# A change to a kernel

A Trainium2 kernel in raw Bass. Each change is traced through the code before it is run; then its result is given, and at the end why.

## The inputs

From the reference program:

~~~python
D_MODEL = 1024
BATCH = 1
SEQ = 1024
DEPTH = 1
HEAD_DIM = 64
N_Q_HEADS = 8
N_KV_HEADS = 2
Q_PER_KV = N_Q_HEADS // N_KV_HEADS
ATTN_WIDTH = N_Q_HEADS * HEAD_DIM
KV_WIDTH = N_KV_HEADS * HEAD_DIM
WINDOW = 128
ATTN_BLOCK = WINDOW
CONV_WIDTH = D_MODEL // 2
CONV_KERNEL = 31
MIX_WIDTH = ATTN_WIDTH + CONV_WIDTH
IN_WIDTH = ATTN_WIDTH + 2 * KV_WIDTH + 2 * CONV_WIDTH
N_EXPERTS = 32
TOP_K = 4
D_EXPERT = D_MODEL
SWIGLU_LIMIT = 7.0
SWIGLU_ALPHA = 1.702
EXPERT_BLOCK = 128
RMS_EPS = 1e-5
LN_EPS = 1e-5
kernel_name = "hymba_conformer_swa_sink_moe"
_drawn_inputs = setup_inputs
def setup_inputs(seed: int = 0) -> dict:
    key = jax.random.key(seed)
    ks = jax.random.split(key, 24)
    f32 = jnp.float32
    def nrm(k, shape, scale):
        return jax.random.normal(k, shape, f32) * scale
    L = DEPTH
    return {
        "x": nrm(ks[0], (BATCH, SEQ, D_MODEL), 1.0),
        "g_mix": 1.0 + nrm(ks[1], (L, D_MODEL), 0.02),
        "w_in": nrm(ks[2], (L, D_MODEL, IN_WIDTH), D_MODEL ** -0.5),
        "b_in": nrm(ks[3], (L, IN_WIDTH), 0.02),
        "sinks": nrm(ks[4], (L, N_Q_HEADS), 0.5),
        "w_dw": nrm(ks[5], (L, CONV_KERNEL, CONV_WIDTH), CONV_KERNEL ** -0.5),
        "b_dw": nrm(ks[6], (L, CONV_WIDTH), 0.02),
        "ln_g": 1.0 + nrm(ks[7], (L, CONV_WIDTH), 0.02),
        "ln_b": nrm(ks[8], (L, CONV_WIDTH), 0.02),
        "g_attn_out": 1.0 + nrm(ks[9], (L, ATTN_WIDTH), 0.02),
        "g_conv_out": 1.0 + nrm(ks[10], (L, CONV_WIDTH), 0.02),
        "w_out": nrm(ks[11], (L, MIX_WIDTH, D_MODEL), MIX_WIDTH ** -0.5),
        "b_out": nrm(ks[12], (L, D_MODEL), 0.02),
        "g_ffn": 1.0 + nrm(ks[13], (L, D_MODEL), 0.02),
        "w_router": nrm(ks[14], (L, D_MODEL, N_EXPERTS), D_MODEL ** -0.5),
        "b_router": nrm(ks[15], (L, N_EXPERTS), 0.01),
        "w1": nrm(ks[16], (L, N_EXPERTS, D_MODEL, 2 * D_EXPERT), D_MODEL ** -0.5),
        "b1": nrm(ks[17], (L, N_EXPERTS, 2 * D_EXPERT), 0.02),
        "w2": nrm(ks[18], (L, N_EXPERTS, D_EXPERT, D_MODEL), D_EXPERT ** -0.5),
        "b2": nrm(ks[19], (L, N_EXPERTS, D_MODEL), 0.02),
        "g_final": 1.0 + nrm(ks[20], (D_MODEL,), 0.02),
    }
def setup_inputs(seed=0):
    import zlib
    import numpy as np
    out = dict(_drawn_inputs(seed))
    spreads = {}
    factors = {'sinks': 4.76, 'b_router': 2.713, 'b1': 6.849, 'b2': 7.955, 'g_final': 2.95}
    for name, (base, spread) in spreads.items():
        noise = np.random.default_rng([zlib.crc32(name.encode()), seed]).standard_normal(out[name].shape)
        drawn = base * np.exp(spread * noise) if base else spread * noise
        out[name] = __import__('jax').numpy.asarray(drawn.astype(out[name].dtype))
    for name, factor in factors.items():
        out[name] = (out[name] * factor).astype(out[name].dtype)
    return out
~~~

## The kernel

This version passes the check below. Parts that the changes do not touch are left out, as marked.

~~~python
import concourse.bass as bass
from concourse import mybir
from contextlib import ExitStack
F32 = mybir.dt.float32
F16 = mybir.dt.float16
BF16 = mybir.dt.bfloat16
U32 = mybir.dt.uint32
I32 = mybir.dt.int32
ALU = mybir.AluOpType
ACT = mybir.ActivationFunctionType
AXX = mybir.AxisListType.X
P = 128
SEQ = 1024
D = 1024
T = SEQ // P
KC = D // P
HEADS, KV, HD = 8, 2, 64
GROUP = HEADS // KV
CW = 512
CT = CW // P
TAPS = 31
NE, TOPK = 32, 4
HALF = 512
UNIT = KC * HALF
KV_UNIT = KC * 256
RING = 3
MIX_UNITS = 6
W1_UNITS, W2_UNITS = 4, 2
ITEM_UNITS = W1_UNITS + W2_UNITS
ITEM_ROWS = 256
WIDTHS = (64, 96, 128, 160, 192, 224, 256)
ITEMS = NE + SEQ * TOPK // ITEM_ROWS
# ... lines 33 to 39 stand in the diff
EPS = 1e-5
SCORE_SCALE = HD ** -0.5
OUT_SCALE = X_SCALE * D ** 0.5
PARAMS = {}
_at = 0
# ... lines 45 to 51 left out
for _name, _n in (("ident", P), ("before", P), ("ones", P), ("iota", NE), ("base", NE),
                  ("token", T), ("item_e", ITEMS), ("item_row", ITEMS), ("eye", NE), ("extra", EXTRA), ("e", 1), ("e_row", 1), ("power", 1),
# ... lines 54 to 57 left out
def hymba_layer_kernel(nc, x, w_units, w_kv, params, rows, b_v, b_router, w_router, b1, b2, consts, table0, zeros, out):
    h_rows = nc.dram_tensor("h_rows", (SEQ + SPARE, D), F32, kind="Internal").ap()
    y_rows = nc.dram_tensor("y_rows", (SEQ + SPARE, D), F32, kind="Internal").ap()
    table = nc.dram_tensor("slot_table", (NE * SEQ, 2), U32, kind="Internal").ap()
    ctx = ExitStack()
    with ctx:
        def sem(name):
            return ctx.enter_context(nc.semaphore(name))
        raw = ctx.enter_context(nc.sbuf_tensor("raw", [P, RING, UNIT], F32))
        whi = ctx.enter_context(nc.sbuf_tensor("whi", [P, RING, UNIT], F16))
        wlo = ctx.enter_context(nc.sbuf_tensor("wlo", [P, RING, UNIT], F16))
        KB = 256
        arena = ctx.enter_context(nc.sbuf_tensor("arena", [P, 111 * KB + 192], F32))
        ps = ctx.enter_context(nc.psum_tensor("ps", [P, 8, HALF], F32))
# ... lines 72 to 84 left out
        A, B, C, DD, G, E, K = 0, 32 * KB, 56 * KB, 65 * KB, 81 * KB, 93 * KB, 101 * KB
# ... lines 86 to 118 left out
        y_sb = view(A + 24 * KB, (2, D))
# ... lines 120 to 122 left out
        l_top = view(C + 4 * KB, (KC, NE))
        l_low = view(C + 5 * KB, (KC, NE))
        l_add = view(C + 6 * KB, (KC, NE))
        glu = view(DD, (2, ITEM_ROWS))
        lin = view(DD + 2 * KB, (2, ITEM_ROWS))
# ... lines 128 to 130 left out
        idx_all = view(DD + 10 * KB, (ITEMS, 2, 2), U32)
        idx_g = view(DD + 11 * KB, (2, 2), U32)
        idx_s = view(DD + 11 * KB + 4, (2, 2), U32)
# ... lines 134 to 180 left out
        itm = view(B, (4, ITEMS))
        mt, rr, t1 = (view(B + KB + 64 * i, (EXTRA,)) for i in range(3))
        items = view(DD + 12 * KB, (4, ITEMS), I32)
        W_LAST = 3 * ITEMS
        raw_full = [sem(f"raw_full{s}") for s in range(RING)]
        hi_done, lo_dve, lo_pool, raw_scaled = sem("hi_done"), sem("lo_dve"), sem("lo_pool"), sem("raw_scaled_pool")
        c_in, g_in, xin = sem("consts_loaded"), sem("g_mix_loaded"), [sem("x_loaded0"), sem("x_loaded1")]
        step_pool, step_dve = sem("waits_passed_pool"), sem("waits_passed_dve")
        setup, eps_p = sem("setup_pool"), sem("eps_added")
        setup_d = sem("setup_dve")
        x_sq, x_rs, x_nd, x_tr, u_hd, u_ld = (sem(n) for n in ("x_squared", "x_rstd", "x_normed", "x_transposed", "u_hi_done", "u_lo_done"))
        proj, ev_a, ev_d = sem("proj_done"), sem("proj_read_act"), sem("proj_read_dve")
        tap_d = sem("taps_done")
        mean_pe, sub_d, vsq_a, var_pe, ve_d, root_a, rstd_d = (sem(n) for n in ("mean_done", "centred", "centred_squared", "var_done", "var_copied", "root_done", "rstd_done"))
        y_d, sgm_a, z_p, s_d, csq_a, ms_pe, mse_d, m_d, mhi_a, mlo_p = (sem(n) for n in (
            "ln_scaled", "swish_sigmoid", "ln_affine", "swish_done", "branch_squared", "meansq_done", "meansq_copied", "branch_normed", "mix_hi_done", "mix_lo_done"))
        sc_pe, mx_d, nm_d, dsk_d, exp_a, den_d, rden_d, pn_p, pt_pe, pta, ptd, ot_pe, og_a = (sem(n) for n in (
            "scores_done", "row_max", "neg_max", "sink_shift", "exp_done", "denominator", "rden", "probs_normed", "probs_transposed", "prob_t_act", "prob_t_dve", "heads_done", "heads_read"))
        r_in, xr_in, xb_p, out_pe, x2_d, x2sq, rs2_p, h_d, h_st, tr_pe, hth, htl = (sem(n) for n in (
            "route_consts", "xr_loaded", "xb_done", "out_done", "x2_done", "x2_squared", "x2_rstd", "h_done", "h_stored", "h_transposed", "ht_hi_done", "ht_lo_done"))
        xr_s = [sem(f"xr_loaded{i}") for i in range(4)]
        rt_pe, ra, ea, gt_pe, rc, gb_pe, acc_d, acc_st, scat = (sem(n) for n in (
            "router_done", "route_step", "gate_exp", "gates_transposed", "gates_t_copied", "gate_bias_done", "acc_done", "acc_stored", "slots_stored"))
        rb = sem("slot_step")
# ... lines 205 to 211 stand in the diff
        gf_in, f_sq, f_rs, f_d, f_st = (sem(n) for n in ("g_final_loaded", "final_squared", "final_rstd", "final_done", "final_stored"))
        block = ctx.enter_context(nc.Block())
        def unit_cols(u):
            return KV_UNIT if u == 3 else UNIT
        def proj_reader(n):
# ... lines 217 to 220 left out
        def wait_mix_unit_used(e, u):
            e.wait_ge(*((proj, (8, 16, 24, 28)[u]) if u < 4 else (out_pe, 2 * T)))
        def wait_split(e, u):
            e.wait_ge(lo_dve, u + 1)
            e.wait_ge(lo_pool, u + 1)
        def split_hi(e, u, slot, n):
            e.activation(whi[:, slot, 0:n], raw[:, slot, 0:n], ACT.Copy, scale=W_SCALE).then_inc(hi_done, 1)
        def split_lo_pool(e, k, slot, a, b):
            part = raw[:, slot, a:b]
            e.tensor_scalar(part, part, W_SCALE, 0.0, ALU.mult, ALU.add).then_inc(raw_scaled, 1)
            e.wait_ge(raw_scaled, k)
            if not isinstance(k, int):
                after_waits(e)
            e.tensor_tensor(wlo[:, slot, a:b], part, whi[:, slot, a:b], ALU.subtract).then_inc(lo_pool, 1)
        def split_lo(e, slot, a, b, done):
            e.scalar_tensor_tensor(out=wlo[:, slot, a:b], in0=raw[:, slot, a:b], scalar=W_SCALE,
                                   in1=whi[:, slot, a:b], op0=ALU.mult, op1=ALU.subtract).then_inc(done, 1)
        def mixer_split(e, u):
            slot, n = u % RING, unit_cols(u)
            if u >= RING:
                wait_mix_unit_used(e, u - RING)
            if e is act_engine[0]:
                e.wait_ge(raw_full[slot], 16 * (u // RING + 1))
                split_hi(e, u, slot, n)
            else:
                e.wait_ge(hi_done, u + 1)
                cut = DVE_SPLIT * n // UNIT
                if e is dve_engine[0]:
                    split_lo(e, slot, 0, cut, lo_dve)
                else:
                    split_lo_pool(e, u + 1, slot, cut, n)
# ... lines 252 to 272 stand in the diff
            a, b = 0, SEQ
            dst = conv[:, c, a:b]
            w = par["w_dw"]
            e.tensor_scalar(dst, cu[:, c % 2, a:b], w[:, c * TAPS:c * TAPS + 1], par["b_dw"][:, c:c + 1],
                            ALU.mult, ALU.add).then_inc(done, 1)
# ... lines 278 to 282 left out
        def _(e):
# ... lines 284 to 289 left out
            def load_unit(u):
                slot = u % RING
                if u >= RING:
                    wait_split(e, u - RING)
                if u == 3:
                    e.dma_start(raw[:, slot, 0:KV_UNIT], w_kv).then_inc(raw_full[slot], 16)
                else:
                    e.dma_start(raw[:, slot, :], w_units[u - (u > 3)]).then_inc(raw_full[slot], 16)
# ... lines 298 to 328 left out
            def item_weights(i, expert, first=0):
                for v in range(first, ITEM_UNITS):
                    for s in (hi_done, lo_dve, lo_pool):
                        e.wait_ge(s, i * ITEM_UNITS + (MIX_UNITS + v - 2))
                    src = w_units[bass.ds(expert * ITEM_UNITS + (MIX_UNITS - 1 + v), 1)].rearrange("a p n -> p (a n)")
                    e.dma_start(raw[:, v % RING, :], src).then_inc(raw_full[v % RING], 16)
            e.wait_ge(lo_pool, MIX_UNITS)
            e.wait_ge(lo_dve, MIX_UNITS)
            for v in range(2, ITEM_UNITS):
                for s in (hi_done, lo_dve, lo_pool):
                    e.wait_ge(s, MIX_UNITS + v - 2)
                e.dma_start(raw[:, v % RING, :], w_units[MIX_UNITS - 1 + v]).then_inc(raw_full[v % RING], 16)
            with e.Fori(1, NE) as i:
                item_weights(i, i)
            e.wait_ge(items_ready, 1)
            last_item = e.value_load(items_flat[0:1, W_LAST:W_LAST + 1], min_val=NE - 1, max_val=ITEMS - 1)
            with e.If(last_item > NE - 1):
                with e.Fori(NE, last_item + 1) as i:
                    expert = e.value_load(items_flat[0:1, bass.ds(i, 1)], min_val=0, max_val=NE - 1)
# ... lines 348 to 355 stand in the diff
                e.dma_start(fin[:, t % 6, :], y_rows[t * P:(t + 1) * P, :]).then_inc(f_in[t % 6], 16)
                if t >= 2:
                    e.wait_ge(f_d, t - 1)
                    e.dma_start(out[(t - 2) * P:(t - 1) * P, :], fin[:, (t - 2) % 6, :]).then_inc(f_st, 16)
            for t in range(T - 2, T):
# ... lines 361 to 364 left out
        def _(e):
# ... lines 366 to 370 left out
            for t in range(T):
# ... lines 372 to 374 left out
                for k in range(KC):
                    last = e.transpose(ps[:, 2 * (t % 2) + k // 4, (k % 4) * P:(k % 4 + 1) * P],
                                       xn[:, k * P:(k + 1) * P], cs["ident"])
                last.then_inc(x_tr, 1)
            n = 0
            for u in range(4):
                slot = u % RING
                wait_split(e, u)
                for tile in range(4 if u < 3 else 1):
                    for half in range(2):
                        e.wait_ge(u_ld, 4 * (half + 1))
# ... lines 386 to 388 left out
                        for k in range(KC):
                            at = k * wide + tile * P
                            toks = slice(half * HALF, (half + 1) * HALF)
                            last = product(ps[:, 4 + n % 4, :], whi[:, slot, at:at + P], wlo[:, slot, at:at + P],
                                           u_hi[:, k, toks], u_lo[:, k, toks], k == 0, k == KC - 1)
                        last.then_inc(proj, 1)
                        n += 1
            for quad in range(2):
                e.wait_ge(*proj_reader(n - 4))
                for tt in range(4):
                    t = quad * 4 + tt
                    for k in range(KC):
                        at = k * 256 + P
                        toks = slice(t * P, (t + 1) * P)
                        last = product(ps[:, 4 + n % 4, tt * P:(tt + 1) * P], u_hi[:, k, toks], u_lo[:, k, toks],
                                       whi[:, 0, at:at + P], wlo[:, 0, at:at + P], k == 0, k == KC - 1)
                last.then_inc(proj, 1)
                n += 1
            def channel_mean(bank, src, done):
                for j in range(CT):
                    last = e.matmul(ps[:, bank, :], mean_w, src[:, j, :], start=(j == 0), stop=(j == CT - 1))
                last.then_inc(done, 1)
            def scores(n):
# ... lines 412 to 418 left out
                for j in range(GROUP):
# ... lines 420 to 422 left out
                    last = e.matmul(dst, ident_b, band_b[:, lo:2 * P], start=False, stop=True)
                last.then_inc(sc_pe, 1)
            def probs_t(n):
# ... lines 426 to 430 left out
                for kb in range(0 if b else 1, 2):
                    for j in range(GROUP):
                        last = e.transpose(ps[:, 4 + kb, j * P:(j + 1) * P],
                                           prob[:, n % 2, j, kb * P:(kb + 1) * P], cs["ident"])
                last.then_inc(pt_pe, 1)
            def heads_t(n):
# ... lines 437 to 443 left out
                first = 0 if b else 1
                for kb in range(first, 2):
                    last = e.matmul(ps[g * HD:(g + 1) * HD, 6, :], v_sb[:, b - 1 + kb, g * HD:(g + 1) * HD],
                                    prob_t[:, kb, :], start=(kb == first), stop=(kb == 1))
                last.then_inc(ot_pe, 1)
# ... lines 449 to 469 left out
            def out_half(t, half):
                slot = (4 + half) % RING
                if t == 0:
                    wait_split(e, 4 + half)
# ... lines 474 to 478 left out
                for c in range(2 * CT):
                    at = c * HALF
                    last = product(ps[:, 2 * (t % 2) + half, :], mix_hi[:, c, toks], mix_lo[:, c, toks],
                                   whi[:, slot, at:at + HALF], wlo[:, slot, at:at + HALF], c == 0, c == 2 * CT - 1)
                last.then_inc(out_pe, 1)
            def h_t(t):
# ... lines 485 to 490 left out
                for k in range(KC):
                    last = e.transpose(ps[:, 4 + k // 4, (k % 4) * P:(k % 4 + 1) * P],
                                       h_sb[:, t % 2, k * P:(k + 1) * P], cs["ident"])
                last.then_inc(tr_pe, 1)
            def router(t):
# ... lines 496 to 501 left out
                for k in range(KC):
                    last = product(ps[:, 6, 0:NE], ht_hi[:, k, :], ht_lo[:, k, :], wr_hi[:, k, :], wr_lo[:, k, :],
                                   k == 0, k == KC - 1)
                last.then_inc(rt_pe, 1)
# ... lines 506 to 511 left out
            def gate_bias(t, half):
# ... lines 513 to 515 left out
                elif half or t:
                    e.wait_ge(acc_d, 2 * t + half)
# ... lines 518 to 535 left out
            for t in range(T):
                last = e.matmul(ps[0:NE, 6, 2 * P:2 * P + 1], mb[:, t, :], ones_b[:, 0:1], start=(t == 0), stop=(t == T - 1))
            last.then_inc(cnt_pe, 1)
# ... lines 539 to 541 left out
            e.matmul(ps[0:1, 7, 0:4 * ITEMS], cs["ones"][0:NE, 0:1], itm[0:NE, :, :].rearrange("p a b -> p (a b)"),
                     start=True, stop=True).then_inc(row_pe, 1)
            def rows_t(block, banks):
                for k in range(KC):
                    last = e.transpose(ps[:, banks + k // 4, (k % 4) * P:(k % 4 + 1) * P],
                                       xg[:, block, k * P:(k + 1) * P], cs["ident"])
                return last
# ... lines 549 to 556 stand in the diff
            def up(u, width):
                slot, pair = u % RING, 2 * (u % 2)
                for tile in range(4):
                    for k in range(KC):
                        at = k * HALF + tile * P
                        last = product(ps[:, pair + tile // 2, (tile % 2) * ITEM_ROWS:(tile % 2) * ITEM_ROWS + width],
                                       whi[:, slot, at:at + P], wlo[:, slot, at:at + P],
                                       xt_hi[:, k, 0:width], xt_lo[:, k, 0:width], k == 0, k == KC - 1)
                last.then_inc(used, 1)
            def all_up(i, width):
# ... lines 567 to 573 stand in the diff
                    body(widths[0])
                    return
                mid = len(widths) // 2
                with e.If(n <= widths[mid - 1]):
                    by_width(n, widths[:mid], body)
                    e.nop()
# ... lines 580 to 588 stand in the diff
                                   whi[:, slot, at:at + HALF], wlo[:, slot, at:at + HALF], k == 0, k == KC - 1)
                return last
            def item(i, n_last):
                n = e.value_load(items_flat[0:1, bass.ds(i + 2 * ITEMS, 1)], min_val=0, max_val=ITEM_ROWS)
                e.wait_ge(xt_ready, i + 1)
                by_width(n, WIDTHS, lambda w: all_up(i, w))
                if not n_last:
                    n_next = e.value_load(items_flat[0:1, bass.ds(i + (2 * ITEMS + 1), 1)], min_val=0, max_val=ITEM_ROWS)
                    transpose_rows(i, n_next)
# ... lines 598 to 615 stand in the diff
                item(i, False)
            item(last_item, True)
        @block.scalar
        def _(e):
            act_engine[0] = e
            e.wait_ge(c_in, N_CONST_DMAS)
            for t in range(T + 1):
# ... lines 623 to 628 left out
                if t >= 1:
                    e.wait_ge(x_tr, t)
                    src = ps[:, 2 * ((t - 1) % 2):2 * ((t - 1) % 2) + 2, :].rearrange("p a (k c) -> p (a k) c", c=P)
                    e.activation(u_hi[:, :, (t - 1) * P:t * P], src, ACT.Copy).then_inc(u_hd, 1)
                if t in (3, 5, 7):
                    mixer_split(e, (3, 5, 7).index(t))
            for n in range(26):
                e.wait_ge(proj, n + 1)
                bank = ps[:, 4 + n % 4, :]
                half = n % 2
                if n < 16 and n % 4 < 2:
                    gi = n // 4 * 2 + half
                    if gi >= 2:
                        e.wait_ge(ev_d, gi - 1)
                    e.activation(sg[:, gi % 2, :], bank, ACT.Sigmoid, scale=1.0 / Z_SCALE,
# ... lines 644 to 655 left out
            def centred_squares(h):
                for j in range(CT):
# ... lines 658 to 660 left out
                    e.activation(sq[:, j, :], conv[:, j, h * HALF:(h + 1) * HALF], ACT.Square).then_inc(vsq_a, 1)
            def exps(n):
# ... lines 663 to 668 left out
                for j in range(GROUP):
                    src = ps[:, 2 * (n % 2) + j // 2, (j % 2) * 2 * P + lo:(j % 2 + 1) * 2 * P]
# ... lines 671 to 677 left out
            def swish(h):
# ... lines 679 to 684 left out
                for j in range(CT):
                    e.wait_ge(s_d, CT * h + j + 1)
                    e.activation(sq[:, j, :], conv[:, j, h * HALF:(h + 1) * HALF], ACT.Square).then_inc(csq_a, 1)
# ... lines 688 to 692 left out
            def mixed_hi(i):
                h = i % 2
                root(h, 3 + i)
                for j in range(CT):
                    src = conv[:, j, h * HALF:(h + 1) * HALF] if i < 2 else heads[h][:, j, :]
                    e.wait_ge(m_d, CT * i + j + 1)
                    e.activation(mix_hi[:, j + (CT if i < 2 else 0), h * HALF:(h + 1) * HALF], src, ACT.Copy).then_inc(mhi_a, 1)
# ... lines 700 to 739 left out
            for t in range(T + 1):
# ... lines 741 to 744 left out
                    if t >= 2:
                        e.wait_ge(tr_pe, t - 1)
                        e.wait_ge(h_st, 16 * (t - 1))
                    e.activation(h_sb[:, t % 2, :], xr[:, t % 4, :], ACT.Square, accum_out=ss2[:, t:t + 1]).then_inc(x2sq, 1)
                if t >= 1:
# ... lines 750 to 772 stand in the diff
            e.activation(xt_hi[:, :, 0:P], ps[:, 4:6, :].rearrange("p a (k c) -> p (a k) c", c=P), ACT.Copy, scale=X_SCALE).then_inc(xt_hd, 1)
            with e.Fori(0, last_item) as i:
                item(i, False)
            item(last_item, True)
            for t in range(T):
# ... lines 778 to 782 left out
        def _(e):
            dve_engine[0] = e
            e.memset(cu[:, 0, 0:TAPS - 1], 0.0).then_inc(setup_d, 1)
            e.memset(cu[:, 1, 0:TAPS - 1], 0.0).then_inc(setup_d, 1)
            def u_lo_part(t):
                e.wait_ge(u_hd, t + 1)
                src = ps[:, 2 * (t % 2):2 * (t % 2) + 2, :].rearrange("p a (k c) -> p (a k) c", c=P)
                e.tensor_tensor(u_lo[:, :, t * P:(t + 1) * P], src, u_hi[:, :, t * P:(t + 1) * P], ALU.subtract).then_inc(u_ld, 1)
            for t in range(T + 1):
# ... lines 792 to 799 left out
                if t in (3, 5, 7):
                    mixer_split(e, (3, 5, 7).index(t))
            e.wait_ge(x_sq, T)
            e.wait_ge(setup, 5)
            for c in range(CT):
                for half in range(2):
                    e.wait_ge(proj, 4 * c + 3 + half)
                    e.wait_ge(ev_a, 2 * c + half + 1)
                    e.scalar_tensor_tensor(out=cu[:, c % 2, TAPS - 1 + half * HALF:TAPS - 1 + (half + 1) * HALF],
                                           in0=ps[:, 4 + (4 * c + 2 + half) % 4, :], scalar=par["b_a"][:, c:c + 1],
                                           in1=sg[:, half, :], op0=ALU.add, op1=ALU.mult).then_inc(ev_d, 1)
# ... lines 811 to 825 left out
            def row_max(n):
# ... lines 827 to 829 left out
                src = ps[:, 2 * (n % 2):2 * (n % 2) + 2, :].rearrange("p a (j c) -> p (a j) c", j=2)
                if n >= 2:
                    e.wait_ge(exp_a, 5 * (n - 1))
                e.tensor_reduce(mxs[:, n % 2, :], src[:, :, lo:2 * P], AXX, ALU.max).then_inc(mx_d, 1)
# ... lines 834 to 838 left out
            def plus_eps(src_done, k, bank, h, done):
                e.wait_ge(src_done, k)
                e.tensor_scalar(rs[:, h, :], ps[:, bank, :], EPS, None, ALU.add).then_inc(done, 1)
# ... lines 842 to 898 left out
            def residual(t):
# ... lines 900 to 902 left out
                e.scalar_tensor_tensor(out=c, in0=ps[:, 2 * (t % 2):2 * (t % 2) + 2, :].rearrange("p a b -> p (a b)"),
                                       scalar=1.0 / Z_SCALE, in1=c, op0=ALU.mult, op1=ALU.add).then_inc(x2_d, 1)
# ... lines 905 to 908 left out
            def h_low(t):
                e.wait_ge(hth, t + 1)
                src = ps[:, 4:6, :].rearrange("p a (k c) -> p (a k) c", c=P)
                e.scalar_tensor_tensor(out=ht_lo, in0=src, scalar=X_SCALE, in1=ht_hi, op0=ALU.mult, op1=ALU.subtract).then_inc(htl, 1)
# ... lines 913 to 940 left out
                step(e.tensor_tensor(posb, ps[:, 6, NE:2 * NE], cs["base"], ALU.add), 1)
# ... lines 942 to 947 left out
            def add_bias(t, half):
                e.wait_ge(gb_pe, 2 * t + half + 1)
# ... lines 950 to 974 left out
            step(e.tensor_scalar(xe[q], cnt[q], float(ITEM_ROWS), None, ALU.is_gt), 2)
            step(e.scalar_tensor_tensor(out=xe[q], in0=cnt[q], scalar=2.0 * ITEM_ROWS, in1=xe[q], op0=ALU.is_gt, op1=ALU.add), 3)
            step(e.scalar_tensor_tensor(out=xe[q], in0=cnt[q], scalar=3.0 * ITEM_ROWS, in1=xe[q], op0=ALU.is_gt, op1=ALU.add), 4)
# ... lines 978 to 983 left out
            step(e.tensor_scalar(itm[q, 0, NE:ITEMS], mt[q], cs["e"][q], None, ALU.mult), 10)
            step(e.tensor_copy(itm[q, 0, 0:NE], cs["item_e"][q, 0:NE]), 11)
            step(e.tensor_scalar(t1[q], rr[q], float(ITEM_ROWS), cs["e_row"][q], ALU.mult, ALU.add), 12)
            step(e.tensor_tensor(itm[q, 1, NE:ITEMS], t1[q], mt[q], ALU.mult), 13)
            step(e.tensor_copy(itm[q, 1, 0:NE], cs["item_row"][q, 0:NE]), 14)
            step(e.tensor_scalar(t1[q], rr[q], -float(ITEM_ROWS), cnt[q], ALU.mult, ALU.add), 15)
            step(e.tensor_tensor(itm[q, 2, NE:ITEMS], t1[q], mt[q], ALU.mult), 16)
            step(e.tensor_scalar(itm[q, 2, 0:NE], cs["eye"][q], cnt[q], None, ALU.mult), 17)
            step(e.tensor_scalar(itm[q, 3, :], cs["item_e"][q], 0.0, xe[q], ALU.mult, ALU.add), 18)
            e.wait_ge(row_pe, 1)
            row = ps[0:1, 7, 0:4 * ITEMS]
            step(e.tensor_copy(items_flat[0:1, 0:2 * ITEMS], row[:, 0:2 * ITEMS]), 19)
            step(e.tensor_scalar(items_flat[0:1, 2 * ITEMS:3 * ITEMS], row[:, 2 * ITEMS:3 * ITEMS], float(ITEM_ROWS), None, ALU.min), 20)
# ... lines 997 to 1016 stand in the diff
                    after_waits(e)
                    with e.If(n > P):
                        e.tensor_scalar(xt_hi[:, :, P:2 * P], src, X_SCALE, None, ALU.mult)
                        e.drain()
                        e.scalar_tensor_tensor(out=xt_lo[:, :, P:2 * P], in0=src, scalar=X_SCALE, in1=xt_hi[:, :, P:2 * P],
                                               op0=ALU.mult, op1=ALU.subtract)
                e.wait_ge(xt_hd, i + 1)
# ... lines 1024 to 1081 stand in the diff
                item(i, False)
            item(last_item, True)
            e.wait_ge(gf_in, 16)
            for t in range(T):
                e.wait_ge(f_rs, t + 2)
# ... lines 1087 to 1089 left out
        def _(e):
# ... lines 1091 to 1094 left out
            e.tensor_scalar(par["b_a"], par["b_a"], Z_SCALE, 0.0, ALU.mult, ALU.add).then_inc(setup, 1)
            e.tensor_scalar(par["w_dw"], par["w_dw"], 1.0 / Z_SCALE, 0.0, ALU.mult, ALU.add).then_inc(setup, 1)
# ... lines 1097 to 1099 left out
            def rstd(dst, src, k):
                e.tensor_scalar(dst, src, D * EPS, 0.0, ALU.add, ALU.add).then_inc(eps_p, 1)
# ... lines 1102 to 1111 left out
            e.tensor_copy(before_b, cs["before"]).then_inc(setup, 1)
# ... lines 1113 to 1122 left out
            def mixed_lo(i):
                h = i % 2
                for j in range(CT):
                    src = conv[:, j, h * HALF:(h + 1) * HALF] if i < 2 else heads[h][:, j, :]
# ... lines 1127 to 1169 left out
            for t in range(T + 2):
# ... lines 1171 to 1175 left out
                if t == 1:
                    e.wait_ge(b1_in, 16)
                    bg, bl = b1_sb[:, 0:KC, :], b1_sb[:, KC:2 * KC, :]
                    e.tensor_scalar(g_top, bg, -Z_SCALE, LIMIT * Z_SCALE, ALU.mult, ALU.add).then_inc(b1_t, 1)
                    e.tensor_scalar(g_add, bg, Z_SCALE, 0.0, ALU.mult, ALU.add).then_inc(b1_t, 1)
                    e.tensor_scalar(l_top, bl, -Z_SCALE, LIMIT * Z_SCALE, ALU.mult, ALU.add).then_inc(b1_t, 1)
                    e.tensor_scalar(l_low, bl, -Z_SCALE, -LIMIT * Z_SCALE, ALU.mult, ALU.add).then_inc(b1_t, 1)
                    e.tensor_scalar(l_add, bl, Z_SCALE, Z_SCALE, ALU.mult, ALU.add).then_inc(b1_t, 1)
                if t >= 2:
                    store_slots(t - 2)
            def list_of(k, row, done):
                src = table[bass.ds(row, ITEM_ROWS), :].rearrange("(b p) w -> p b w", p=P)
                e.dma_start(idx_all[:, bass.ds(k, 1), :, :].rearrange("p a b w -> p (a b) w"), src).then_inc(done, 16)
            src = table.rearrange("(x s p) w -> p x s w", p=P, s=SEQ // P)
            for blk in range(2):
                e.dma_start(idx_all[:, 0:NE, blk, :], src[:, :, blk, :]).then_inc(idx_in, 16)
            e.wait_ge(items_ready, 1)
            last_item = e.value_load(items_flat[0:1, W_LAST:W_LAST + 1], min_val=NE - 1, max_val=ITEMS - 1)
            e.wait_ge(idx_in, 32)
            with e.If(last_item > NE - 1):
                with e.Fori(NE, last_item + 1) as k:
                    row = e.value_load(items_flat[0:1, bass.ds(k + ITEMS, 1)], min_val=0, max_val=(NE - 1) * SEQ + 3 * ITEM_ROWS)
# ... lines 1198 to 1200 left out
            def gather(blk, rows=P):
                e.indirect_dma_start(xg[0:rows, blk, :], None, h_rows, bass.IndirectOffsetOnAxis(ap=idx_g[0:rows, blk, 0:1], axis=0)).then_inc(xg_in[blk], 16)
            def scatter(blk, rows=P):
                e.indirect_dma_start(y_rows, bass.IndirectOffsetOnAxis(ap=idx_s[0:rows, blk, 0:1], axis=0), y_sb[0:rows, blk, :], None,
                                     compute_op=ALU.add).then_inc(ysc[blk], 16)
            def fetch_rows(k, n=None):
                e.tensor_copy(idx_g.rearrange("p a b -> p (a b)"), idx_all[:, bass.ds(k, 1), :, :].rearrange("p a b w -> p (a b w)")).then_inc(ig, 1)
                e.wait_ge(ig, k + 1)
                after_waits(e)
                gather(0)
                if n is None:
                    gather(1)
                else:
                    with e.If(n > P):
# ... lines 1215 to 1220 stand in the diff
                    n_next = e.value_load(items_flat[0:1, bass.ds(i + (2 * ITEMS + 1), 1)], min_val=0, max_val=ITEM_ROWS)
# ... lines 1222 to 1246 stand in the diff
            e.wait_ge(gf_in, 16)
            e.tensor_scalar(g_final, g_final, D ** 0.5, 0.0, ALU.mult, ALU.add).then_inc(f_rs, 1)
            for t in range(T):
                e.wait_ge(f_sq, t + 1)
                rstd(rs3[:, t:t + 1], ss3[:, t:t + 1], 2 * T + t + 1).then_inc(f_rs, 1)
def _constants(np):
# ... lines 1253 to 1263 left out
    put("base", np.tile(np.arange(NE) * SEQ, (P, 1)))
    put("token", r[:, None] + P * np.arange(T)[None, :])
    ne = np.arange(NE)
    e_of = np.zeros((NE, ITEMS))
# ... lines 1268 to 1275 left out
    slot = np.arange(NE * SEQ)
    table = np.stack([SEQ + slot % SPARE, 0 * slot], axis=1).astype(np.uint32)
    return c, table
def kernel(**inputs):
# ... lines 1280 to 1288 left out
    conv_a, gate = w_in[:, att + 2 * kvw:att + 2 * kvw + CW], w_in[:, att + 2 * kvw + CW:]
# ... lines 1290 to 1294 left out
    down = w2.reshape(NE, KC, P, W2_UNITS, HALF).transpose(0, 3, 2, 1, 4).reshape(NE, W2_UNITS, P, UNIT)
# ... lines 1296 to 1324 left out
~~~

## The check

Each version is built for the chip and then run in the instruction-level simulator with its race detector on. The run must end, and the outputs must be finite and agree with the reference within bounds. A version can fail by a data race, a semaphore race, a deadlock, NaN or inf, wrong values, a read of memory that it has not written, or a refusal by the build. The simulator fills memory that was never written with NaN and refuses most reads of bytes that still belong to an earlier tile.

## Change 1, to the kernel above

~~~diff
--- before.py
+++ after.py
@@ -33,7 +33,7 @@
 EXTRA = ITEMS - NE
 FEW = 16
 SPARE = ITEM_ROWS
-DVE_SPLIT = 2688
+DVE_SPLIT = 2304
 W_SCALE, X_SCALE = 64.0, 16.0
 Z_SCALE = W_SCALE * X_SCALE
 LIMIT, ALPHA = 7.0, 1.702
@@ -205,7 +205,7 @@
         init = sem("tables_initialised")
         cnt_pe, it_d, st_pe, row_pe, items_ready = (sem(n) for n in ("counts_done", "item_step", "starts_done", "item_rows_done", "items_ready"))
         b1_in, b1_t, idx_in, clr = sem("b1_loaded"), sem("b1_tables"), sem("lists_loaded"), sem("expert_cleared")
-        zfree, used, xt_ready, xt_hd, t_done, act_done = (sem(n) for n in ("z_banks_free", "units_used", "xt_ready", "xt_hi_done", "rows_transposed", "act_done"))
+        used, xt_ready, xt_hd, t_done = (sem(n) for n in ("units_used", "xt_ready", "xt_hi_done", "rows_transposed"))
         ig, is_, xg_in = sem("idx_gather"), sem("idx_scatter"), [sem("rows_gathered0"), sem("rows_gathered1")]
         dch, sig_a, ahi_a, yd, ysc = sem("dve_expert_step"), sem("sigmoid_done"), sem("act_hi_done"), sem("y_done"), [sem("y_scattered0"), sem("y_scattered1")]
         f_in = [sem(f"final_loaded{i}") for i in range(6)]
@@ -252,21 +252,19 @@
         act_engine, dve_engine, pool_engine = [None], [None], [None]
         def after_waits(e):
             e.sem_inc(step_pool if e is pool_engine[0] else step_dve, 1)
-        def item_split(e, i, v):
-            slot = v % RING
+        def item_hi(e, i, v):
             e.wait_ge(used, i * ITEM_UNITS + (v - 2))
-            if v == 2:
-                e.wait_ge(out_pe, 2 * T)
-            if e is act_engine[0]:
-                e.wait_ge(raw_full[slot], i * 32 + 16 * (3 + v // RING))
-                split_hi(e, v, slot, UNIT)
-            else:
-                e.wait_ge(hi_done, i * ITEM_UNITS + (MIX_UNITS + v + 1))
-                if e is dve_engine[0]:
-                    split_lo(e, slot, 0, DVE_SPLIT, lo_dve)
-                else:
-                    after_waits(e)
-                    split_lo_pool(e, i * ITEM_UNITS + (MIX_UNITS + v + 1), slot, DVE_SPLIT, UNIT)
+            e.wait_ge(raw_full[v % RING], i * 32 + 16 * (3 + v // RING))
+            split_hi(e, v, v % RING, UNIT)
+        def item_lo_dve(e, i, v):
+            e.wait_ge(hi_done, i * ITEM_UNITS + (MIX_UNITS + v + 1))
+            split_lo(e, v % RING, 0, DVE_SPLIT, lo_dve)
+        def item_lo_pool(e, i, v):
+            e.wait_ge(hi_done, i * ITEM_UNITS + (MIX_UNITS + v + 1))
+            after_waits(e)
+            split_lo_pool(e, i * ITEM_UNITS + (MIX_UNITS + v + 1), v % RING, DVE_SPLIT, UNIT)
+        DCH0 = 8
+        CLIPPED, MADE, SPLIT = (4, 11, 19, 27), (7, 15, 23, 31), (12, 20, 28, 32)
         items_flat = items.rearrange("p a b -> p (a b)")
         N_CONST_DMAS = 16 * 5
         def taps(e, c, done):
@@ -348,8 +346,8 @@
                     item_weights(i, expert)
             e.nop()
             e.dma_start(g_final, rows[3]).then_inc(gf_in, 16)
-            e.wait_ge(ysc[0], last_item * 16 + 16)
-            e.wait_ge(ysc[1], last_item * 16 + 16)
+            e.wait_ge(ysc[0], last_item * 16 + 32)
+            e.wait_ge(ysc[1], last_item * 16 + 32)
             for t in range(T):
                 if t >= 6:
                     e.wait_ge(f_st, 16 * (t - 5))
@@ -549,8 +547,7 @@
             def transpose_rows(i, n):
                 e.wait_ge(xg_in[0], i * 16 + 32)
                 e.wait_ge(xg_in[1], i * 16 + 32)
-                e.wait_ge(yd, i * 2)
-                e.wait_ge(zfree, i * 4 + 5)
+                e.wait_ge(dch, i * 32 + (DCH0 + CLIPPED[2]))
                 with e.If(n > P):
                     rows_t(1, 0)
                 rows_t(0, 6).then_inc(t_done, 1)
@@ -567,7 +564,8 @@
                 for u in range(W1_UNITS):
                     e.wait_ge(lo_dve, i * ITEM_UNITS + (MIX_UNITS + u + 1))
                     e.wait_ge(lo_pool, i * ITEM_UNITS + (MIX_UNITS + u + 1))
-                    e.wait_ge(zfree, i * 4 + (u + 1))
+                    if u >= 2:
+                        e.wait_ge(dch, i * 32 + (DCH0 + CLIPPED[u - 2]))
                     up(u, width)
             def by_width(n, widths, body):
                 if len(widths) == 1:
@@ -580,9 +578,9 @@
                 with e.Else():
                     by_width(n, widths[mid:], body)
                     e.nop()
-            def down(half, blk):
+            def down(half, blk, first, last_k):
                 slot = (W1_UNITS + half) % RING
-                for k in range(KC):
+                for k in range(first, last_k):
                     at = k * HALF
                     toks = slice(blk * P, (blk + 1) * P)
                     last = product(ps[:, 4 + 2 * half + blk, :], act_hi[:, k, toks], act_lo[:, k, toks],
@@ -598,18 +596,23 @@
                 for half in range(W2_UNITS):
                     e.wait_ge(lo_dve, i * ITEM_UNITS + (MIX_UNITS + W1_UNITS + half + 1))
                     e.wait_ge(lo_pool, i * ITEM_UNITS + (MIX_UNITS + W1_UNITS + half + 1))
-                    e.wait_ge(act_done, i * 4 + 4)
-                    e.wait_ge(yd, i * 2)
-                    if half and not n_last:
+                    if half == 0:
+                        e.wait_ge(dch, i * 32 + (DCH0 + SPLIT[2]))
+                    elif not n_last:
                         e.wait_ge(xt_ready, i + 2)
                     with e.If(n > P):
-                        down(half, 1)
-                    down(half, 0).then_inc(used, 1)
+                        down(half, 1, 0, KC - 2)
+                    down(half, 0, 0, KC - 2)
+                    if half == 0:
+                        e.wait_ge(dch, i * 32 + (DCH0 + SPLIT[3]))
+                    with e.If(n > P):
+                        down(half, 1, KC - 2, KC)
+                    down(half, 0, KC - 2, KC).then_inc(used, 1)
             e.wait_ge(items_ready, 1)
             last_item = e.value_load(items_flat[0:1, W_LAST:W_LAST + 1], min_val=NE - 1, max_val=ITEMS - 1)
             e.wait_ge(xg_in[0], 16)
             e.wait_ge(xg_in[1], 16)
-            e.wait_ge(zfree, 2)
+            e.wait_ge(items_ready, 1)
             rows_t(1, 0)
             rows_t(0, 4).then_inc(t_done, 1)
             with e.Fori(0, last_item) as i:
@@ -750,23 +753,28 @@
                     e.wait_ge(ra, 11 * (t - 1) + 5)
                     e.activation(ex, mx8[:, 0:TOPK], ACT.Exp, bias=nm0, accum_out=se).then_inc(ea, 1)
             mixer_split(e, 7)
+            mixer_split(e, 8)
             def rows_hi(i):
                 e.wait_ge(t_done, i + 1)
                 e.activation(xt_hi[:, :, 0:P], ps[:, 6:8, :].rearrange("p a (k c) -> p (a k) c", c=P),
                              ACT.Copy, scale=X_SCALE).then_inc(xt_hd, 1)
-            def gated(i, u):
-                e.wait_ge(dch, i * 32 + (8 * u + 4))
+            def sigmoid(i, u):
+                e.wait_ge(dch, i * 32 + (DCH0 + CLIPPED[u]))
                 e.activation(sig, glu, ACT.Sigmoid, scale=ALPHA / Z_SCALE).then_inc(sig_a, 1)
-                e.wait_ge(dch, i * 32 + (8 * u + 7))
+            def act_high(i, u):
+                e.wait_ge(dch, i * 32 + (DCH0 + MADE[u]))
                 e.activation(act_hi[:, 2 * u:2 * u + 2, :], act, ACT.Copy).then_inc(ahi_a, 1)
             def item(i, n_last):
-                for u in range(ITEM_UNITS):
-                    if u < 4 or not n_last:
-                        item_split(e, i, u + 2)
-                    if u < W1_UNITS:
-                        gated(i, u)
-                    if u == 3 and not n_last:
-                        rows_hi(i + 1)
+                for u in range(3):
+                    sigmoid(i, u)
+                    item_hi(e, i, u + 3)
+                    act_high(i, u)
+                sigmoid(i, 3)
+                act_high(i, 3)
+                if not n_last:
+                    rows_hi(i + 1)
+                    for v in (6, 7, 8):
+                        item_hi(e, i, v)
             e.wait_ge(items_ready, 1)
             last_item = e.value_load(items_flat[0:1, W_LAST:W_LAST + 1], min_val=NE - 1, max_val=ITEMS - 1)
             e.wait_ge(t_done, 1)
@@ -997,20 +1005,17 @@
             e.tensor_scalar(items_flat[0:1, 3 * ITEMS:4 * ITEMS], row[:, 3 * ITEMS:4 * ITEMS], float(NE - 1), None, ALU.add).then_inc(items_ready, 1)
             mixer_split(e, 7)
             for a in (glu, lin, act):
-                e.memset(a, 0.0).then_inc(clr, 1)
+                e.memset(a, 0.0).then_inc(dch, 1)
             e.wait_ge(out_pe, 2 * T)
             for a in (xt_hi, xt_lo, act_hi, act_lo, y_sb):
-                e.memset(a, 0.0).then_inc(clr, 1)
-            e.wait_ge(clr, 8)
-            def block1_rows():
-                src = ps[:, 0:2, :].rearrange("p a (k c) -> p (a k) c", c=P)
-                return src
+                e.memset(a, 0.0).then_inc(dch, 1)
+            e.wait_ge(dch, DCH0)
             def rows_low(i, n, first=False):
                 e.wait_ge(t_done, i + 1)
                 src = ps[:, 0:2, :].rearrange("p a (k c) -> p (a k) c", c=P)
                 if first:
                     e.tensor_scalar(xt_hi[:, :, P:2 * P], src, X_SCALE, None, ALU.mult).then_inc(clr, 1)
-                    e.wait_ge(clr, 9)
+                    e.wait_ge(clr, 1)
                     e.scalar_tensor_tensor(out=xt_lo[:, :, P:2 * P], in0=src, scalar=X_SCALE, in1=xt_hi[:, :, P:2 * P],
                                            op0=ALU.mult, op1=ALU.subtract)
                 else:
@@ -1024,58 +1029,69 @@
                 src = ps[:, 4:6, :] if first else ps[:, 6:8, :]
                 e.scalar_tensor_tensor(out=xt_lo[:, :, 0:P], in0=src.rearrange("p a (k c) -> p (a k) c", c=P), scalar=X_SCALE,
                                        in1=xt_hi[:, :, 0:P], op0=ALU.mult, op1=ALU.subtract).then_inc(xt_ready, 1)
-            def swiglu(i, u, expert, w):
-                base = 8 * u
+            def clip(i, u, expert, w):
+                e.wait_ge(used, i * ITEM_UNITS + (u + 1))
+                e.wait_ge(dch, i * 32 + (DCH0 + (MADE[u - 1] if u else 0)))
                 for p in range(2):
-                    bank = 2 * (u % 2) + p
-                    j = 2 * u + p
+                    bank, j = 2 * (u % 2) + p, 2 * u + p
                     e.tensor_scalar(glu[:, p, 0:w], ps[:, bank, 0:w], g_top[:, j, bass.ds(expert, 1)],
                                     g_add[:, j, bass.ds(expert, 1)], ALU.min, ALU.add).then_inc(dch, 1)
-                    last = e.tensor_scalar(lin[:, p, 0:w], ps[:, bank, ITEM_ROWS:ITEM_ROWS + w], l_top[:, j, bass.ds(expert, 1)],
-                                           l_low[:, j, bass.ds(expert, 1)], ALU.min, ALU.max).then_inc(dch, 1)
+                    e.tensor_scalar(lin[:, p, 0:w], ps[:, bank, ITEM_ROWS:ITEM_ROWS + w], l_top[:, j, bass.ds(expert, 1)],
+                                    l_low[:, j, bass.ds(expert, 1)], ALU.min, ALU.max).then_inc(dch, 1)
+            def make(i, u, expert, w):
                 e.wait_ge(sig_a, i * 4 + (u + 1))
                 e.scalar_tensor_tensor(out=gs[:, :, 0:w], in0=glu[:, :, 0:w], scalar=X_SCALE / Z_SCALE ** 2, in1=sig[:, :, 0:w],
                                        op0=ALU.mult, op1=ALU.mult).then_inc(dch, 1)
-                e.wait_ge(dch, i * 32 + (base + 5))
+                e.wait_ge(dch, i * 32 + (DCH0 + MADE[u] - 2))
                 for p in range(2):
                     e.scalar_tensor_tensor(out=act[:, p, 0:w], in0=lin[:, p, 0:w], scalar=l_add[:, 2 * u + p, bass.ds(expert, 1)],
                                            in1=gs[:, p, 0:w], op0=ALU.add, op1=ALU.mult).then_inc(dch, 1)
+            def act_low(i, u, w):
                 e.wait_ge(ahi_a, i * 4 + (u + 1))
                 e.tensor_tensor(act_lo[:, 2 * u:2 * u + 2, 0:w], act[:, :, 0:w], act_hi[:, 2 * u:2 * u + 2, 0:w],
                                 ALU.subtract).then_inc(dch, 1)
+            def output(i, half, w):
+                e.wait_ge(used, i * ITEM_UNITS + (W1_UNITS + half + 1))
+                if half == 0:
+                    e.wait_ge(ysc[0], i * 16 + 16)
+                    e.wait_ge(ysc[1], i * 16 + 16)
+                gate = [idx_all[:, bass.ds(i, 1), blk, 1].bitcast(F32) for blk in range(2)]
+                for blk in reversed(range(w // P)):
+                    last = e.tensor_scalar(y_sb[:, blk, half * HALF:(half + 1) * HALF], ps[:, 4 + 2 * half + blk, :], gate[blk],
+                                           1.0 / Z_SCALE, ALU.mult, ALU.mult)
+                last.then_inc(yd, 1)
+            def item_of_width(i, expert, w, n_next):
+                clip(i, 0, expert, w)
+                item_lo_dve(e, i, 2)
+                make(i, 0, expert, w)
+                for u in (1, 2):
+                    clip(i, u, expert, w)
+                    act_low(i, u - 1, w)
+                    item_lo_dve(e, i, u + 2)
+                    make(i, u, expert, w)
+                clip(i, 3, expert, w)
+                act_low(i, 2, w)
+                make(i, 3, expert, w)
+                act_low(i, 3, w)
+                if n_next is not None:
+                    rows_low(i + 1, n_next)
+                item_lo_dve(e, i, 5)
+                for half in range(W2_UNITS):
+                    output(i, half, w)
+                    if n_next is not None:
+                        item_lo_dve(e, i, 6 + half)
             def item(i, n_last):
                 n = e.value_load(items_flat[0:1, bass.ds(i + 2 * ITEMS, 1)], min_val=0, max_val=ITEM_ROWS)
                 expert = e.value_load(items_flat[0:1, bass.ds(i, 1)], min_val=0, max_val=NE - 1)
-                for u in range(ITEM_UNITS):
-                    if u < 4 or not n_last:
-                        item_split(e, i, u + 2)
-                    e.wait_ge(used, i * ITEM_UNITS + (u + 1))
-                    if u < W1_UNITS:
-                        e.wait_ge(dch, i * 32 + 8 * u)
-                        after_waits(e)
-                        with e.If(n > P):
-                            swiglu(i, u, expert, ITEM_ROWS)
-                        with e.Else():
-                            swiglu(i, u, expert, P)
-                        e.engine_nop().then_inc(zfree, 1)
-                        e.engine_nop().then_inc(act_done, 1)
-                        if u == 3 and not n_last:
-                            n_next = e.value_load(items_flat[0:1, bass.ds(i + (2 * ITEMS + 1), 1)], min_val=0, max_val=ITEM_ROWS)
-                            rows_low(i + 1, n_next)
-                    else:
-                        half = u - W1_UNITS
-                        if half == 0:
-                            e.wait_ge(ysc[0], i * 16)
-                            e.wait_ge(ysc[1], i * 16)
-                        after_waits(e)
-                        gate = [idx_all[:, bass.ds(i, 1), blk, 1].bitcast(F32) for blk in range(2)]
-                        with e.If(n > P):
-                            e.tensor_scalar(y_sb[:, 1, half * HALF:(half + 1) * HALF], ps[:, 5 + 2 * half, :], gate[1], 1.0 / Z_SCALE, ALU.mult, ALU.mult)
-                        e.tensor_scalar(y_sb[:, 0, half * HALF:(half + 1) * HALF], ps[:, 4 + 2 * half, :], gate[0], 1.0 / Z_SCALE,
-                                        ALU.mult, ALU.mult).then_inc(yd, 1)
+                n_next = None
+                if not n_last:
+                    n_next = e.value_load(items_flat[0:1, bass.ds(i + (2 * ITEMS + 1), 1)], min_val=0, max_val=ITEM_ROWS)
+                with e.If(n > P):
+                    item_of_width(i, expert, ITEM_ROWS, n_next)
+                with e.Else():
+                    item_of_width(i, expert, P, n_next)
             e.wait_ge(items_ready, 1)
             last_item = e.value_load(items_flat[0:1, W_LAST:W_LAST + 1], min_val=NE - 1, max_val=ITEMS - 1)
-            e.engine_nop().then_inc(zfree, 2)
             rows_low(0, None, first=True)
             e.wait_ge(idx_in, 32)
             with e.Fori(0, last_item) as i:
@@ -1215,6 +1231,19 @@
                         gather(1)
                     with e.Else():
                         gather(1, FEW)
+            def scatter_rows(i, n, k):
+                e.wait_ge(ysc[0], k)
+                e.wait_ge(ysc[1], k)
+                after_waits(e)
+                e.tensor_copy(idx_s.rearrange("p a b -> p (a b)"), idx_all[:, bass.ds(i, 1), :, :].rearrange("p a b w -> p (a b w)")).then_inc(is_, 1)
+                e.wait_ge(is_, i + 2)
+                e.wait_ge(yd, i * 2 + 2)
+                after_waits(e)
+                scatter(0)
+                with e.If(n > P):
+                    scatter(1)
+                with e.Else():
+                    scatter(1, FEW)
             def item(i, n_last):
                 n = e.value_load(items_flat[0:1, bass.ds(i + 2 * ITEMS, 1)], min_val=0, max_val=ITEM_ROWS)
                 if not n_last:
@@ -1222,25 +1251,18 @@
                     e.wait_ge(t_done, i + 1)
                     after_waits(e)
                     fetch_rows(i + 1, n_next)
-                for u in range(ITEM_UNITS):
-                    if u < 4 or not n_last:
-                        item_split(e, i, u + 2)
-                e.wait_ge(ysc[0], i * 16)
-                e.wait_ge(ysc[1], i * 16)
-                after_waits(e)
-                e.tensor_copy(idx_s.rearrange("p a b -> p (a b)"), idx_all[:, bass.ds(i, 1), :, :].rearrange("p a b w -> p (a b w)")).then_inc(is_, 1)
-                e.wait_ge(is_, i + 1)
-                e.wait_ge(yd, i * 2 + 2)
-                after_waits(e)
-                scatter(0)
-                with e.If(n > P):
-                    scatter(1)
-                with e.Else():
-                    scatter(1, FEW)
+                for v in range(2, 6 if n_last else 8):
+                    item_lo_pool(e, i, v)
+                scatter_rows(i, n, i * 16 + 16)
             e.wait_ge(h_st, 16 * T)
             e.wait_ge(out_pe, 2 * T)
             fetch_rows(0)
             mixer_split(e, 7)
+            e.tensor_copy(idx_s.rearrange("p a b -> p (a b)"), idx_all[:, 0, :, :].rearrange("p b w -> p (b w)")).then_inc(is_, 1)
+            e.wait_ge(is_, 1)
+            e.wait_ge(dch, DCH0)
+            scatter(0, FEW)
+            scatter(1, FEW)
             with e.Fori(0, last_item) as i:
                 item(i, False)
             item(last_item, True)
~~~

### Trace

1. The hunks in order.
   - `DVE_SPLIT` goes from 2688 to 2304, moving the DVE/Pool column cut in `raw`/`wlo`.
   - Semaphores `zfree` and `act_done` go.
   - `item_split` becomes `item_hi`, `item_lo_dve` and `item_lo_pool`. `DCH0`, `CLIPPED`, `MADE` and `SPLIT` are new.
   - SP's final `ysc` waits rise by 16.
   - PE: `transpose_rows`, `all_up`, `down` and the start-up waits now use `dch` or `items_ready`.
   - ACT: adds `mixer_split(e, 8)` and reorders the item.
   - DVE: memsets count on `dch`, `clr` counts from 1, and `swiglu` is cut into `clip`, `make`, `act_low`, with `output` beside them. One `If` now covers the item.
   - Pool: `scatter_rows` is factored out, and two 16-row scatters precede the loop, touching `idx_s`, `y_sb`, `y_rows`, `ysc`, `is_`.

2. The cut. In `mixer_split`, `cut = DVE_SPLIT * n // UNIT` gives 2304 for n = 4096 and 1152 for the KV unit of 2048. DVE takes [0, cut) and Pool takes [cut, n), with no gap or overlap. Item units use the same constant in both halves.

3. `dch` arithmetic. The memsets give 3 + 5 = 8 = `DCH0`. Inside one item DVE increments in this order:
   - clip0 1-4, gs0 5, act0 6-7
   - clip1 8-11, low0 12, gs1 13, act1 14-15
   - clip2 16-19, low1 20, gs2 21, act2 22-23
   - clip3 24-27, low2 28, gs3 29, act3 30-31, low3 32

   This matches `CLIPPED` (4,11,19,27), `MADE` (7,15,23,31) and `SPLIT` (12,20,28,32). The total is 32, the item stride. `MADE[u] - 2` is 5, 13, 21, 29, exactly each gs. Both width branches emit the same counts. Only DVE increments `dch`.

4. Is `act` overwritten while ACT or DVE reads it? act1 writes (14-15) wait for `dch` 13, which covers low0 at 12, and low0 waited for `ahi_a`. Is `glu`/`lin` overwritten early? Clip u waits for `MADE[u-1]`, after `sig_a` and both act reads. `sig` is rewritten by `sigmoid(i, u)` after `CLIPPED[u]`, later than gs(u-1). For u = 0 the clip waits for i*32+8, the whole previous item. These close.

5. `act_hi` against PE's `down` of item i-1: `act_high(i, 0)` waits for MADE[0]. That follows clip0's `used >= i*6+1`, an increment by PE's first `up` of item i. The Trainium skill (tensor engine page) states that matmuls start and complete in program order, so the earlier downs are finished. Closed, for `act_lo` too.

6. Weight ring. ACT's unit 8 is slot 2. It waits for `out_pe` 16 and `raw_full[2] >= 48`, the loads of units 2, 5 and 8. SP issues unit 8 after counts of 6, so there is no cycle. `item_hi(i, 3)` waits for `used` i*6+1 and `raw_full[0]` i*32+64, the fourth load. `item_hi(i, 8)` waits for i*6+6, when slot 2 is free. The lo parts wait only for `hi_done` i*6+v+7, but ACT passed its `used` wait before that increment, so `wlo` is free. In item 0 DVE's v=2 needs `hi_done` 9, given by the new `mixer_split(e, 8)`. The last item runs ACT v=3..5 and DVE/Pool v=2..5, the last of the six units SP loaded for it. Counts agree.

7. PSUM banks. `up` u=2 reuses banks 0,1 after CLIPPED[0], and u=3 reuses banks 2,3 after CLIPPED[1]. u=0 of the next item comes after `xt_ready`. u=1 comes after the previous `down` waited for SPLIT[3]=32, past CLIPPED[3]. `transpose_rows` puts block 1 in banks 0,1 after CLIPPED[2].

   Block 0 goes to banks 6,7, formerly guarded by `yd`. Does `output(i-1, 1)` finish first? It precedes clip2 of item i on DVE, whose queue the skill calls strict FIFO. So increment 19 of item i follows those reads. `down` half 0 uses banks 4,5 after item i's `dch`. Half 1 uses 6,7 after `xt_ready >= i + 2`, or for the last item after that same `dch` wait.

8. The split `down`. k 0..5 needs act blocks u=0..2, and `SPLIT[2]` = 28 covers them. k 6,7 waits for 32. Block 1 is in bank 5 and block 0 in bank 4 (7 and 6 for half 1), so a start flag in one cannot clear the other's bits. The flags remain `k == 0` and `k == KC - 1` in `product`. Closed.

9. PE start-up. `zfree >= 2` becomes `items_ready >= 1`. DVE raises it after its `residual` reads of banks 0-3, its `h_low` reads of 4-5 and its row reads of bank 7. `h_low` itself waited for `hth`, ACT's read. PE then writes 0,1 and 4,5. ACT and DVE reads of the transposes are covered by `xt_ready` 1.

10. Cycle search, item i. The chain is PE up0, clip0, sigmoid0, hi3, DVE lo2, make0, act_high0. Then up1 (its unit split in the previous item), clip1, low0, lo3, make1. up2 needs lo2 and CLIPPED[0]; up3 needs lo3 and CLIPPED[1]. After clip3 come low2, make3, low3, `rows_low`. That needs `t_done` i+2, and PE reached the transpose after up3 with CLIPPED[2] already met. Then lo5, output0 after `used` +5, lo6 after ACT's hi6 (`used` +4), output1, lo7. down0 needs lo4, already issued; down1 needs lo5 and `xt_ready`. No wait depends on a later instruction of its own engine.

11. `ysc`. The start-up scatters bring both to 16 and `is_` to 1. Item 0 waits for 16, then `is_` 2 and `yd` 2, and leaves `ysc` at 32. `output(1, 0)` waits for 32, so `y_sb` is free. The last item leaves last_item*16+32, SP's new threshold. One scatter per semaphore is in flight at a time, so no partial fill is shared, a hazard of which the skill's DMA page warns.

12. Source of the start-up scatters. `y_sb` is the last memset, covered by `e.wait_ge(dch, DCH0)`. `idx_s` is copied as four words and waited for with `is_` 1. `idx_all[:, 0]` is covered by `idx_in` 32. The values added are zero, and rows inside the pair are tokens or distinct spare rows. Item 0's add to the same rows waits for 16.

13. Are `y_rows` fully stored when these accumulates read them? They run far earlier than the old first scatter, and the skill says a plain write landing between an accumulate's read and write is lost. The stores count on `acc_st`; its waits are in lines left out. The printed Pool lines show none. By the printed lines, DVE's arrival at DCH0 shows that the accumulators were computed, not that their DMA landed. The printed lines do not establish a missing order either, so this stays the open risk.

14. Removed `after_waits` on DVE: `step_dve` has no printed waiter. The old `swiglu` ran a dynamic-operand instruction directly behind a wait, and `wait_ge` itself holds the queue. `clr` now counts a single increment and waits for 1. `output` writes both blocks and increments on the last one, block 0, in FIFO order.

15. Weighing. Every counter, bank and ring slot traced agrees with its producer, and no cycle was found. The riskiest new access is the start-up accumulate into `y_rows`. Its source is closed by `e.wait_ge(dch, DCH0)` and its successor by `e.wait_ge(ysc[0], k)`; its order after the `acc_st` stores rests on lines left out. The forecast is a pass, with a data race there as the main alternative.

Verdict before the run: it passes the check (chance of passing: 70 in 100).

### Result

The version failed with a data race.

~~~text
RaceCondition: Single-core race (core 0)
WRITE(arena) without proper synchronization with prior op WRITE(arena) which is DVE instruction #501, but this WRITE is only synchronized with DVE instructions through #496.
Prior Instruction I-10523 : DVE Memset wait:S[out_done]>=16 out=[dt.uint32@arena_set+2048:[[28608, 128], [1, 1024]]] mode=Const constant=0  update:S[dve_expert_step]++1
Current Instruction I-9283 : ACT Activation wait:S[rows_transposed]>=1 out=[dt.float16@arena_set+4096:[[57216, 128], [256, 8], [1, 128]]] in=[dt.float32@ps_set+2048:[[4096, 128], [1, 1024]], 0, 16, 0] func=ActivationFunctionType.Copy  update:S[xt_hi_done]++1
~~~

## Trying a fix

The message names two writes of `xt_hi`: DVE's zeroing memset, #501, and ACT's copy of the first transposed rows, released by `rows_transposed` >= 1. Their starts agree: 28608 four-byte words are 57216 two-byte elements. ACT is ordered behind DVE only through #496. Counting back from #501 over the `act`, `lin` and `glu` memsets and unit 7's `split_lo` makes #496 the increment of `items_ready`. PE's start-up wait was `zfree` >= 2, raised after the eight memsets; the change made it `items_ready`, raised before them, so `t_done` no longer carries the memsets to ACT. Step 9 checked only bank reads. PE must wait for all eight memsets: `dch` >= `DCH0`, there, because ACT already waits for PE. The other memset tiles' printed first users wait for `dch`, or run on DVE.

~~~diff
--- before.py
+++ after.py
@@ -613,5 +613,5 @@
             e.wait_ge(xg_in[0], 16)
             e.wait_ge(xg_in[1], 16)
-            e.wait_ge(items_ready, 1)
+            e.wait_ge(dch, DCH0)
             rows_t(1, 0)
             rows_t(0, 4).then_inc(t_done, 1)
~~~

`dch` reaches 8 only when the memsets are complete, and PE's `t_done` hands that to ACT before its copy. The count also follows `items_ready`, so the bank reads stay covered. No cycle arises: the memsets need `out_pe` 16 and ACT's unit 7, both independent of PE's start-up transposes. The main risk is a second fault hidden until now, above all the start-up scatters into `y_rows` against the stores counted by `acc_st`. A pass is somewhat more likely. Chance of passing: 66 in 100.

The patched version passed the check.

The run confirms that waiting for `dch` at `DCH0` orders the memset before ACT's write; the patched version was not run on a chip. This cures the fault: PE's wait carries the memsets again, as `zfree` did. For the reported pair alone the fourth count of `dch`, that of the `xt_hi` memset, would be enough. The patch gives up only the overlap of PE's start-up transposes with DVE's split of unit 7 and the memsets. The rest of the change stands. The numbers 28608 and 57216, read above as starts, are the partition steps of the two operands; the starts are 2048 four-byte words and 4096 two-byte elements, both byte 8192 of `arena` in each partition.

## Why change 1 failed

The Trainium skill's architecture overview says engines run in parallel and synchronize only through semaphores. A wait therefore orders only what its producer finished, or was itself ordered behind, before the increment that it counts.

Before the change, `e.engine_nop().then_inc(zfree, 2)` stood below DVE's `e.wait_ge(clr, 8)`, and PE handed that order on through `t_done`.

On a chip a late memset could therefore zero `xt_hi` values that ACT wrote for the first item. How often it would happen is unknown.

The trace in hindsight. Step 9 went wrong. It quoted the swap "`zfree >= 2` becomes `items_ready >= 1`" and asked only whether the PSUM banks were free, as if the old wait protected nothing else.

Following ACT's first `xt_hi` write back through `t_done` to `items_ready` would have shown the gap. ACT's first printed `dch` wait, in `sigmoid`, comes after that write.

Step 3 counted the memsets but asked only about their sum. Step 12 named the `DCH0` wait that protects Pool without asking for ACT's counterpart. Step 15's forecast of a pass fell with step 9.

The open risk of step 13, the start-up scatters into `y_rows`, was not what the message reported. The patched version leaves those lines alone and passed the check, so the race detector found no missing order there.

To carry over. When a wait is replaced by one on an earlier event of the same producer, list everything the producer does or waits for between the two increments. Check each buffer read or written there against every engine reached through the wait, SBUF initialisation as well as PSUM banks, and look for another wait that still orders the two.
